# A change to a kernel

A Trainium2 kernel in Tile. Each change is traced through the code before it is run; then its result is given, and at the end why.

## The inputs

From the reference program:

~~~python
D_MODEL = 1024
BATCH = 1
SEQ = 1024
DEPTH = 1
DEC_BATCH = 8
DEC_SEQ = 8
PAST_LEN = 8192
PAGE_SIZE = 128
D_MIX = D_MODEL
A_HEADS = 4
A_WIDTH = D_MIX // 4
A_HEAD_DIM = A_WIDTH // A_HEADS
CHUNK = 128
B_WIDTH = D_MIX // 4
CONV_B = 3
C_WIDTH = D_MIX // 2
SSM_HEAD_DIM = 64
SSM_HEADS = C_WIDTH // SSM_HEAD_DIM
SSM_GROUPS = 2
SSM_HPG = SSM_HEADS // SSM_GROUPS
D_STATE = 128
CONV_C = 4
SSD_CHUNK = 128
SSM_CONV_DIM = C_WIDTH + 2 * SSM_GROUPS * D_STATE
D_FF = 4 * D_MODEL
EPS = 1e-5
D_IN = 2 * A_WIDTH + 3 * B_WIDTH + C_WIDTH + SSM_CONV_DIM + SSM_HEADS
kernel_name = "hybrid_chunkmlp_shortconv_ssd_decoder_step"
_drawn_inputs = setup_inputs
def setup_inputs(seed: int = 0) -> dict:
    key = jax.random.key(seed)
    ks = jax.random.split(key, 24)
    nrm = lambda k, shape, s: jax.random.normal(k, shape, jnp.float32) * s
    dt0 = jnp.exp(jax.random.uniform(ks[10], (DEPTH, SSM_HEADS), jnp.float32)
                  * (np.log(0.1) - np.log(0.001)) + np.log(0.001))
    return {
        "x_prompt": nrm(ks[0], (BATCH, SEQ, D_MODEL), 1.0),
        "x_sample": nrm(ks[1], (DEC_BATCH, DEC_SEQ, D_MODEL), 1.0),
        "state_conv": nrm(ks[2], (DEPTH, DEC_BATCH, CONV_B - 1, B_WIDTH), 0.5),
        "state_ssm_conv": nrm(ks[3], (DEPTH, DEC_BATCH, CONV_C - 1, SSM_CONV_DIM), 1.0),
        "state_ssm": nrm(ks[4], (DEPTH, DEC_BATCH, SSM_HEADS, SSM_HEAD_DIM, D_STATE), 0.1),
        "norm1": 1.0 + nrm(ks[5], (DEPTH, D_MODEL), 0.02),
        "w_in": nrm(ks[6], (DEPTH, D_MODEL, D_IN), D_MODEL ** -0.5),
        "w_s": nrm(ks[7], (DEPTH, A_HEADS, CHUNK, CHUNK), CHUNK ** -0.5),
        "b_s": nrm(ks[8], (DEPTH, A_HEADS, CHUNK), 0.1),
        "conv_w": nrm(ks[9], (DEPTH, CONV_B, B_WIDTH), CONV_B ** -0.5),
        "ssm_conv_w": nrm(ks[11], (DEPTH, CONV_C, SSM_CONV_DIM), CONV_C ** -0.5),
        "ssm_conv_b": nrm(ks[12], (DEPTH, SSM_CONV_DIM), 0.02),
        "dt_bias": dt0 + jnp.log(-jnp.expm1(-dt0)),
        "a_log": jnp.log(jax.random.uniform(ks[13], (DEPTH, SSM_HEADS), jnp.float32, 1.0, 16.0)),
        "d_skip": 1.0 + nrm(ks[14], (DEPTH, SSM_HEADS), 0.02),
        "ssm_norm": 1.0 + nrm(ks[15], (DEPTH, C_WIDTH), 0.02),
        "w_out": nrm(ks[16], (DEPTH, D_MIX, D_MODEL), D_MIX ** -0.5),
        "norm2": 1.0 + nrm(ks[17], (DEPTH, D_MODEL), 0.02),
        "w_ff1": nrm(ks[18], (DEPTH, D_MODEL, D_FF), D_MODEL ** -0.5),
        "w_ff2": nrm(ks[19], (DEPTH, D_FF, D_MODEL), D_FF ** -0.5),
        "final_norm": 1.0 + nrm(ks[20], (D_MODEL,), 0.02),
    }
def setup_inputs(seed=0):
    import zlib
    import numpy as np
    out = dict(_drawn_inputs(seed))
    spreads = {}
    factors = {'d_skip': 5.107, 'ssm_norm': 4.669, 'norm2': 3.635, 'final_norm': 8.776, 'b_s': 5.525}
    for name, (base, spread) in spreads.items():
        noise = np.random.default_rng([zlib.crc32(name.encode()), seed]).standard_normal(out[name].shape)
        drawn = base * np.exp(spread * noise) if base else spread * noise
        out[name] = __import__('jax').numpy.asarray(drawn.astype(out[name].dtype))
    for name, factor in factors.items():
        out[name] = (out[name] * factor).astype(out[name].dtype)
    return out
~~~

## The kernel

This version passes the check below. Parts that the changes do not touch are left out, as marked.

~~~python
import itertools
from contextlib import ExitStack
import concourse.bass as bass
import concourse.tile as tile
from concourse import mybir
F32 = mybir.dt.float32
F32R = mybir.dt.float32r
BF16 = mybir.dt.bfloat16
AF = mybir.ActivationFunctionType
ALU = mybir.AluOpType
PSUM = bass.MemoryType.PSUM
DRAM = bass.MemoryType.DRAM
P = 128
D = 1024
KT = D // P
SEQ = 1024
NB = 8
NJ = 8
TS = NB * NJ
T = SEQ + TS
L = 128
NC = SEQ // L
H = 8
HD = 64
NF = 32
EPS = 1e-5
CH = ((0, 364), (364, 364), (728, 360))
NH = T // 2
NQ = NH // 2
FB = 4
NFB = NF // FB
# ... lines 32 to 37 left out
NT = 4
NW = NQ // NT
NR = 32
PCOLS = {}
def _layout():
    o = 0
    for name, n in (("g1", 8), ("wdt", 64), ("eps", 1), ("ones", 128), ("dtb", 8), ("alog", 8), ("sconvw", 32),
                    ("sconvb", 8), ("ident", 128), ("tri", 128), ("btri", 64), ("btrid", 64),
                    ("bones", 64), ("bmask", 8), ("mask4", 4), ("cmask", 120), ("eye64", 64), ("eye2", 8), ("sst", 192),
                    ("convw", 6), ("cst", 32), ("dskip", 4), ("g2", 8), ("gf", 8), ("snorm", 4),
                    ("bs", 4), ("bss", 4), ("wst", 512), ("wsst", 256)):
        PCOLS[name] = (o, n)
        o += n
    return o
PC = _layout()
PC_A = PCOLS["eps"][0] + 1
PC_B = PCOLS["convw"][0]
PC_W = PCOLS["wst"][0]
HC = (0, 256, 1024)
N_WARM = 8
F_BG, F_CG, F_HB, F_Z, F_XS, F_B, F_C = 4, 6, 8, 10, 14, 18, 20
F_U, F_V = 0, 2
W_IN_ORDER = (F_B, F_B + 1, F_C, F_C + 1, F_XS, F_XS + 1, F_XS + 2, F_XS + 3, F_CG, F_HB, F_BG, F_CG + 1,
              F_HB + 1, F_BG + 1, F_Z, F_Z + 1, F_Z + 2, F_Z + 3, F_V, F_V + 1, F_U, F_U + 1)
def body(nc, tc, I, O):
    ctx = ExitStack()
    V, S, G, PE, SY = nc.vector, nc.scalar, nc.gpsimd, nc.tensor, nc.sync
    const = ctx.enter_context(tc.tile_pool(name="const", bufs=1))
    wstp = ctx.enter_context(tc.tile_pool(name="wstp", bufs=2))
    whlp = ctx.enter_context(tc.tile_pool(name="whlp", bufs=2))
    bigp = ctx.enter_context(tc.tile_pool(name="bigp", bufs=1))
    midp = ctx.enter_context(tc.tile_pool(name="midp", bufs=8))
    statp = ctx.enter_context(tc.tile_pool(name="statp", bufs=1))
    dram = ctx.enter_context(tc.tile_pool(name="dram", bufs=1, space=DRAM))
    cp = const.tile([P, PC_W], F32, name="cp")
    big = bigp.tile([P, KT * 2 * T], F32R, name="big")
    def C(name):
        o, n = PCOLS[name]
        return cp[:, o:o + n]
    def load_w(src):
        st = wstp.tile([P, 1024], F32, name="wst")
        SY.dma_start(out=st, in_=src)
        return st
    def split_w(st, cuts=(0, 1024), pool=None):
        w = (pool or whlp).tile([P, 2, 1024], F32R, name="whl")
        for a, b in zip(cuts, cuts[1:]):
            S.copy(out=w[:, 0, a:b], in_=st[:, a:b])
            V.tensor_tensor(out=w[:, 1, a:b], in0=st[:, a:b], in1=w[:, 0, a:b].bitcast(F32),
                            op=ALU.subtract)
        return w
    w_plan = [I["w_in"][f] for f in W_IN_ORDER] + [I["w_out"][f] for f in range(KT)] * 2
    w_st, w_sp = {}, {}
    w_pos = [0]
    def w_load(i):
        if i < len(w_plan) and i not in w_st:
            w_st[i] = load_w(w_plan[i])
    def w_split(i):
        if i < len(w_plan) and i not in w_sp:
            w_sp[i] = split_w(w_st[i], HC if i == 0 else (0, 1024))
    def next_w():
        i = w_pos[0]
        w_pos[0] += 1
        w_load(i)
        w_split(i)
        w_load(i + 1)
        w_split(i + 1)
        w_load(i + 2)
        return w_sp[i]
    def mm3(ps, w, k, xt, c0, n, start, stop):
        hi, lo = w[:, 0, k * P:(k + 1) * P], w[:, 1, k * P:(k + 1) * P]
        xh, xl = xt[:, 0, c0:c0 + n], xt[:, 1, c0:c0 + n]
        PE.matmul(ps[:, :n], hi, xh, start=start, stop=False)
        PE.matmul(ps[:, :n], lo, xh, start=False, stop=False)
        PE.matmul(ps[:, :n], hi, xl, start=False, stop=stop)
    def gemm_units(w, xts, ks, evac, hooks=(), first=None):
        for c, (c0, n) in enumerate(CH):
            ps = first if first is not None and c == 0 else gp.tile([P, 512], F32, name="gps", tag="g")
            for i, k in enumerate(ks):
                mm3(ps, w, k, xts[k], c0, n, i == 0, i == len(ks) - 1)
            if c < len(hooks):
                hooks[c]()
            evac(c, ps)
            yield
    def gemm(w, xts, ks, evac, hooks=(), first=None):
        for _ in gemm_units(w, xts, ks, evac, hooks, first):
            pass
    def gemm_k_outer(w, xts, ks, evac):
        pss = [gp.tile([P, 512], F32, name="gps", tag="g") for _ in CH]
        for i, k in enumerate(ks):
            for ps, (c0, n) in zip(pss, CH):
                mm3(ps, w, k, xts[k], c0, n, i == 0, i == len(ks) - 1)
        for c, ps in enumerate(pss):
            evac(c, ps)
    def rms_scale(psums, tp, ttag, ss, dst, nfeat, parts=True):
        if parts:
            hi = tp.tile([P, T], F32R, name="rhi", tag=ttag)
            lo = tp.tile([P, T], F32R, name="rlo", tag=ttag)
            S.copy(out=hi, in_=ss)
            V.tensor_tensor(out=lo, in0=ss, in1=hi.bitcast(F32), op=ALU.subtract)
            for ps, (c0, n) in zip(psums, CH):
                PE.matmul(ps[:, :n], ones, hi[:, c0:c0 + n], start=True, stop=False)
                PE.matmul(ps[:, :n], ones, lo[:, c0:c0 + n], start=False, stop=True)
        v = tp.tile([P, T], F32, name="rv", tag=ttag)
        t = tp.tile([P, T], F32, name="rt", tag=ttag)
        for ps, (c0, n) in zip(psums, CH):
            if not parts:
                PE.matmul(ps[:, :n], C("ones"), ss[:, c0:c0 + n], start=True, stop=True)
            S.activation(out=t[:, c0:c0 + n], in_=ps[:, :n], func=AF.Ln, bias=C("eps"),
                         scale=1.0 / nfeat)
            V.tensor_scalar(out=v[:, c0:c0 + n], in0=ps[:, :n], scalar1=1.0 / nfeat, scalar2=EPS,
                            op0=ALU.mult, op1=ALU.add)
        S.activation(out=dst, in_=t, func=AF.Exp, scale=-0.5)
        for c0, n in CH:
            cs = slice(c0, c0 + n)
            V.tensor_tensor(out=t[:, cs], in0=dst[:, cs], in1=dst[:, cs], op=ALU.mult)
            V.scalar_tensor_tensor(out=t[:, cs], in0=t[:, cs], scalar=-0.5, in1=v[:, cs],
                                   op0=ALU.mult, op1=ALU.mult)
            V.scalar_tensor_tensor(out=dst[:, cs], in0=t[:, cs], scalar=1.5, in1=dst[:, cs],
                                   op0=ALU.add, op1=ALU.mult)
    p1 = ExitStack()
    tmpp = p1.enter_context(tc.tile_pool(name="tmpp", bufs=2))
    cbp = p1.enter_context(tc.tile_pool(name="cbp", bufs=2))
    catp = p1.enter_context(tc.tile_pool(name="catp", bufs=2))
    sml = p1.enter_context(tc.tile_pool(name="sml", bufs=1))
    pps = ExitStack()
    gp = pps.enter_context(tc.tile_pool(name="gp", bufs=3, space=PSUM))
    ap = pps.enter_context(tc.tile_pool(name="ap", bufs=5, space=PSUM))
    ones = const.tile([P, P], F32R, name="onesr")
    def aslots():
        return [ap.tile([P, 512], F32, name="aps", tag="a") for _ in CH]
    ss = statp.tile([P, T], F32, name="ss")
    rstd = statp.tile([P, T], F32, name="rstd")
    wdt = sml.tile([P, KT, 32], F32, name="wdt")
    G.memset(wdt, 0.0)
    warm = tmpp.tile([P, 512], BF16, name="warm", tag="t")
    G.memset(warm, 0.0)
    wps = ap.tile([P, 512], F32, name="aps", tag="a")
    for i in range(N_WARM):
        PE.matmul(wps, warm[:, :P], warm, start=i == 0, stop=i == N_WARM - 1)
    xg = []
    xts = []
    for k in range(KT):
        xt = midp.tile([P, 1112], F32, name="xt", tag="mid")
        xts.append(xt)
        if k == 0:
            SY.dma_start(out=xt[:, :364], in_=I["xT"][k][:, :364])
            S.dma_start(out=cp[:, :PC_A], in_=I["cpack"][:, :PC_A])
            st0 = w_st[0] = wstp.tile([P, 1024], F32, name="wst")
# ... lines 186 to 194 left out
    def square(k):
        xt = xts[k][:, :T]
        S.activation(out=ss if k == 0 else xt, in_=xt, func=AF.Square)
    def add_square(k):
        if k > 0:
            V.tensor_tensor(out=ss, in0=ss, in1=xts[k][:, :T], op=ALU.add)
    V.tensor_tensor(out=wdt[:, :, 0:8], in0=C("wdt").rearrange("p (k m) -> p k m", m=8),
                    in1=C("g1").unsqueeze(2).broadcast_to([P, KT, 8]), op=ALU.mult)
    psd = ap.tile([P, 512], F32, name="aps", tag="a")
    DTQ = SEQ // 4
    def dt_products(k):
        parts = [(j, 0, DTQ, j * DTQ) for j in range(4)] + [(j, DTQ, 32, SEQ + 32 * j) for j in range(2)]
        for j, o, n, t in parts:
            PE.matmul(psd[32 * j:32 * j + 32, o:o + n], wdt[:, k], xts[k][:, t:t + n],
                      start=k == 0 and o == 0, stop=k == KT - 1, skip_group_check=True)
    for k in range(KT):
        xt = xts[k]
        dt_products(k)
        b = big[:, k * 2 * T:(k + 1) * 2 * T].rearrange("p (h t) -> p h t", h=2)
        g = C("g1")[:, k:k + 1]
        for a, e in (((0, 364), (364, T)) if k == 0 else ((0, T),)):
            if k > 2:
                S.activation(out=b[:, 0, a:e], in_=xt[:, a:e], func=AF.Identity, scale=g)
            else:
                V.tensor_scalar(out=b[:, 0, a:e], in0=xt[:, a:e], scalar1=g, scalar2=None, op0=ALU.mult)
        if k == 0:
            w_split(0)
        V.scalar_tensor_tensor(out=b[:, 1], in0=xt[:, :T], scalar=g, in1=b[:, 0].bitcast(F32),
                               op0=ALU.mult, op1=ALU.subtract)
        if k:
            square(k - 1)
        if k > 2:
            add_square(k - 2)
        xg.append(b)
    w_split(1)
    square(KT - 1)
    add_square(KT - 2)
    add_square(KT - 1)
    def evac_mul(c, ps, dst, rhs=None):
        rhs = rstd if rhs is None else rhs
        c0, n = CH[c]
        V.tensor_tensor(out=dst[:, c0:c0 + n], in0=ps[:, :n], in1=rhs[:, c0:c0 + n], op=ALU.mult)
    def pad_parts(buf, pad, src, c):
        c0, n = CH[c]
        if c < 2:
            return [(buf[:, pad + c0:pad + c0 + n], src[:, :n], lambda a: a[:, c0:c0 + n])]
        m, w = SEQ - c0, NJ + pad
        sb = buf[:, pad + SEQ:pad + SEQ + NB * w].rearrange("p (b w) -> p b w", w=w)
        rows = lambda a: a.rearrange("p (b w) -> p b w", w=NJ)
        return [(buf[:, pad + c0:pad + SEQ], src[:, :m], lambda a: a[:, c0:SEQ]),
                (sb[:, :, pad:], rows(src[:, m:n]), lambda a: rows(a[:, SEQ:T]))]
    def evac_pad(c, ps, buf, pad, rhs=None):
        rhs = rstd if rhs is None else rhs
        for o, i, tok in pad_parts(buf, pad, ps, c):
            V.tensor_tensor(out=o, in0=i, in1=tok(rhs), op=ALU.mult)
    S.copy(out=ones, in_=C("ones"))
    stC = sml.tile([P, 8, 27], F32, name="stC")
    xcS = sml.tile([P, 8, TS], F32, name="xcS")
    mids = {}
    def conv_c(i, buf):
        sb = buf[:, 3 + SEQ:].rearrange("p (b w) -> p b w", w=11)
        G.tensor_copy(out=stC[:, i, 0:3], in_=buf[:, SEQ:SEQ + 3])
        G.tensor_copy(out=stC[:, i, 3:27].rearrange("p (b w) -> p b w", w=3), in_=sb[:, :, 8:11])
        o = midp.tile([P, 1112], F32, name="xc", tag="mid")
        w = C("sconvw")[:, i * 4:i * 4 + 4]
        S.activation(out=o, in_=buf[:, 0:1112], func=AF.Identity, scale=w[:, 0:1],
                     bias=C("sconvb")[:, i:i + 1])
        for k in range(1, 4):
            V.scalar_tensor_tensor(out=o, in0=buf[:, k:k + 1112], scalar=w[:, k:k + 1], in1=o,
                                   op0=ALU.mult, op1=ALU.add)
        S.activation(out=o, in_=o, func=AF.Silu)
        G.tensor_copy(out=xcS[:, i].rearrange("p (b w) -> p b w", w=NJ),
                      in_=o[:, 1024:1112].rearrange("p (b w) -> p b w", w=11)[:, :, 3:11])
        mids[i] = o
    def new_buf(pad, prev):
        w = NJ + pad
        buf = cbp.tile([P, 1115], F32, name="cb", tag="cb")
        G.memset(buf[:, 0:pad], 0.0)
        G.tensor_copy(out=buf[:, pad + SEQ:pad + SEQ + NB * w].rearrange("p (b w) -> p b w", w=w)[:, :, 0:pad],
                      in_=prev.rearrange("p (b w) -> p b w", w=pad))
        return buf
    def proj_c(i, hooks=()):
        buf = new_buf(3, C("sst")[:, i * 24:(i + 1) * 24])
        gemm(next_w(), xg, range(KT), lambda c, ps: evac_pad(c, ps, buf, 3), hooks)
        conv_c(i, buf)
    ps0 = [gp.tile([P, 512], F32, name="gps", tag="g") for _ in CH]
    w0 = next_w()
    for k in range(KT):
        for h in range(2):
            for ps, (c0, n) in zip(ps0, CH):
                PE.matmul(ps[:, :n], w0[:, 0, k * P:(k + 1) * P], xg[k][:, h, c0:c0 + n],
                          start=k == 0 and h == 0, stop=k == KT - 1 and h == 1)
            if h == 0:
                for ps, (c0, n) in zip(ps0, CH):
                    PE.matmul(ps[:, :n], w0[:, 1, k * P:(k + 1) * P], xg[k][:, 0, c0:c0 + n],
                              start=False, stop=False)
    buf = new_buf(3, C("sst")[:, 4 * 24:5 * 24])
    for c in range(3):
        for o, i, tok in pad_parts(buf, 3, ps0[c], c):
            S.copy(out=o, in_=i)
    dtT = tmpp.tile([P, T], F32, name="dtT", tag="t")[:, :DTQ + 32]
    S.copy(out=dtT[:, :DTQ], in_=psd[:, :DTQ])
    S.copy(out=dtT[:64, DTQ:], in_=psd[:64, DTQ:DTQ + 32])
    buf5 = new_buf(3, C("sst")[:, 5 * 24:6 * 24])
    gemm(next_w(), xg, range(KT), lambda c, ps: evac_pad(c, ps, buf5, 3),
         first=ap.tile([P, 512], F32, name="aps", tag="a"), hooks=[lambda: rms_scale(aslots(), catp, "yb", ss, rstd, D, False)])
    for c in range(3):
        for o, i, tok in pad_parts(buf, 3, ps0[c], c):
            V.tensor_tensor(out=o, in0=o, in1=tok(rstd), op=ALU.mult)
    conv_c(4, buf)
    for j in range(4):
        r = slice(32 * j, 32 * j + 32)
        V.tensor_tensor(out=dtT[r, :DTQ], in0=dtT[r, :DTQ], in1=rstd[r, j * DTQ:(j + 1) * DTQ], op=ALU.mult)
        if j < 2:
            V.tensor_tensor(out=dtT[r, DTQ:], in0=dtT[r, DTQ:], in1=rstd[r, SEQ + 32 * j:SEQ + 32 * j + 32],
                            op=ALU.mult)
    conv_c(5, buf5)
    xb = sml.tile([P, 9, 8], F32, name="xb")
    ee = sml.tile([P, 9, 8], F32, name="ee")
    e2 = sml.tile([P, 9, 8], F32, name="e2")
    s2 = sml.tile([P, 9, 8], F32, name="s2")
    dt = sml.tile([P, 9, 8], F32, name="dt")
    av = sml.tile([P, 9, 8], F32, name="av")
    na = sml.tile([P, 8], F32, name="na")
    dpv = []
    def dt_tokens(cs):
        if not dpv:
            dps = ap.tile([P, 512], F32, name="aps", tag="a")
            dpv.append(dps[:, :72].rearrange("p (c h) -> p c h", h=8))
        for c in cs:
            if c < NC:
                o = 32 * (c // 2)
# ... lines 327 to 332 left out
    def softplus():
# ... lines 334 to 336 left out
        V.tensor_tensor(out=xb[:, 0:NC], in0=dpv[0][:, 0:NC], in1=bias8, op=ALU.add)
        V.tensor_tensor(out=xb[:TS, NC], in0=dpv[0][:TS, NC], in1=C("dtb")[:TS], op=ALU.add)
        S.activation(out=ee, in_=xb, func=AF.Abs)
        S.activation(out=ee, in_=ee, func=AF.Exp, scale=-1.0)
        V.tensor_scalar(out=e2, in0=ee, scalar1=2.0, scalar2=None, op0=ALU.add)
        V.reciprocal(out=e2, in_=e2)
        V.tensor_tensor(out=ee, in0=ee, in1=e2, op=ALU.mult)
        V.tensor_tensor(out=s2, in0=ee, in1=ee, op=ALU.mult)
        V.tensor_scalar(out=e2, in0=s2, scalar1=2.0 / 17, scalar2=2.0 / 15, op0=ALU.mult, op1=ALU.add)
        for q in (13, 11, 9, 7, 5, 3, 1):
            V.tensor_tensor(out=e2, in0=e2, in1=s2, op=ALU.mult)
            V.tensor_scalar(out=e2, in0=e2, scalar1=2.0 / q, scalar2=None, op0=ALU.add)
        V.tensor_tensor(out=e2, in0=e2, in1=ee, op=ALU.mult)
        V.scalar_tensor_tensor(out=dt, in0=xb, scalar=0.0, in1=e2, op0=ALU.max, op1=ALU.add)
        S.activation(out=na, in_=C("alog"), func=AF.Exp)
        V.tensor_scalar(out=na, in0=na, scalar1=-1.0, scalar2=None, op0=ALU.mult)
        V.tensor_tensor(out=av, in0=dt, in1=na.unsqueeze(1).broadcast_to([P, 9, 8]), op=ALU.mult)
    asm = sml.tile([TS, NB, 8], F32, name="asm")
    cum = sml.tile([P, 64], F32, name="cum")
    cumS = sml.tile([P, 8], F32, name="cumS")
    cumT = sml.tile([64, L], F32, name="cumT")
    cumTS = sml.tile([8, TS], F32, name="cumTS")
    scr = dram.tile([64, L], F32, name="scr")
    scrS = dram.tile([8, TS], F32, name="scrS")
    ecum = sml.tile([P, 64], F32, name="ecum")
    ecumS = sml.tile([P, 8], F32, name="ecumS")
    cd = sml.tile([P, 64], F32, name="cd")
    cdS = sml.tile([P, NB, 8], F32, name="cdS")
    dend = sml.tile([P, 64], F32, name="dend")
    dendS = sml.tile([TS, 8], F32, name="dendS")
    def cumsums():
        aP = av[:, 0:NC].rearrange("p c h -> p (c h)")
        aS = av[:TS, NC]
        V.tensor_tensor(out=asm, in0=aS.unsqueeze(1).broadcast_to([TS, NB, 8]),
                        in1=C("bmask")[:TS].unsqueeze(2).broadcast_to([TS, NB, 8]), op=ALU.mult)
        cps = ap.tile([P, 512], F32, name="aps", tag="a")
# ... lines 373 to 380 left out
        V.tensor_copy(out=cumT, in_=cps[:64, 256:384])
        V.tensor_copy(out=cumTS, in_=cps[:8, 384:448])
        V.tensor_copy(out=cum, in_=cps[:, 0:64])
        V.tensor_copy(out=cumS, in_=cps[:, 192:200])
        SY.dma_start(out=scr, in_=cumT)
        SY.dma_start(out=scrS, in_=cumTS)
        V.tensor_tensor(out=dend, in0=cps[:, 64:128], in1=cum, op=ALU.subtract)
        V.tensor_tensor(out=dendS, in0=cps[:TS, 200:208], in1=cumS[:TS], op=ALU.subtract)
# ... lines 389 to 393 left out
        S.activation(out=cdS, in_=cps[:, 128:192].rearrange("p (b h) -> p b h", h=8), func=AF.Exp)
    for i, hooks in ((6, [lambda: dt_tokens((0, 1, 2)), lambda: dt_tokens((3, 4, 5)), softplus]), (7, ()), (0, ()), (1, [cumsums]), (2, ()), (3, ())):
        proj_c(i, hooks)
    S.dma_start(out=O["stC"], in_=stC)
    stB = sml.tile([P, 2, 18], F32, name="stB")
    catB = []
    V.tensor_tensor(out=ss, in0=rstd, in1=rstd, op=ALU.mult)
    def proj_b(i):
        cg = tmpp.tile([P, T], F32, name="cg", tag="t")
        yield from gemm_units(next_w(), xg, range(KT),
                              lambda c, ps: evac_mul(c, ps, cg, ss))
        buf = new_buf(2, C("cst")[:, i * 16:(i + 1) * 16])
        yield from gemm_units(next_w(), xg, range(KT),
                              lambda c, ps: evac_pad(c, ps, buf, 2, cg))
        sb = buf[:, 2 + SEQ:2 + SEQ + 80].rearrange("p (b w) -> p b w", w=10)
        G.tensor_copy(out=stB[:, i, 0:2], in_=buf[:, SEQ:SEQ + 2])
        G.tensor_copy(out=stB[:, i, 2:18].rearrange("p (b w) -> p b w", w=2), in_=sb[:, :, 8:10])
        y = catp.tile([P, T], F32, name="yb", tag="yb")
        yield from gemm_units(next_w(), xg, range(KT),
                              lambda c, ps: evac_mul(c, ps, y))
        cv = cbp.tile([P, 1115], F32, name="cv", tag="cb")
        w = C("convw")[:, i * 3:i * 3 + 3]
        W = 1104
        S.activation(out=cv[:, :W], in_=buf[:, 0:W], func=AF.Identity, scale=w[:, 0:1])
        for k in range(1, 3):
            V.scalar_tensor_tensor(out=cv[:, :W], in0=buf[:, k:k + W], scalar=w[:, k:k + 1],
                                   in1=cv[:, :W], op0=ALU.mult, op1=ALU.add)
        V.tensor_tensor(out=y[:, :SEQ], in0=y[:, :SEQ], in1=cv[:, :SEQ], op=ALU.mult)
        V.tensor_tensor(out=y[:, SEQ:].rearrange("p (b w) -> p b w", w=NJ),
                        in0=y[:, SEQ:].rearrange("p (b w) -> p b w", w=NJ),
                        in1=cv[:, SEQ:SEQ + 80].rearrange("p (b w) -> p b w", w=10)[:, :, 2:10],
                        op=ALU.mult)
        catB.append(y)
    p2 = ExitStack()
    ssd = p2.enter_context(tc.tile_pool(name="ssd", bufs=2))
    hT = ssd.tile([P, 512], F32, name="hT", bufs=1)
    ident = C("ident")
    def hp(a):
        return a.rearrange("p (h e) -> p h e", e=HD)
    def bc(a, n):
        return a.unsqueeze(2).broadcast_to([a.shape[0], a.shape[1], n])
    def ssd_front(n, xsrc, bsrc, csrc, dtc, dendc, cumc, dec, mask):
        xps = ap.tile([P, 512], F32, name="aps", tag="a")
        for i in range(4):
            PE.transpose(xps[:n, i * P:(i + 1) * P], xsrc(i), ident)
        bps = ap.tile([P, 512], F32, name="aps", tag="a")
# ... lines 440 to 442 left out
        xdt = ssd.tile([P, 512], F32, name="xdt", tag="xdt")
        V.tensor_tensor(out=hp(xdt)[:n], in0=hp(xps)[:n], in1=bc(dtc, HD), op=ALU.mult)
        xw = ssd.tile([P, 512], F32, name="xw", tag="xw")
        V.tensor_tensor(out=hp(xw)[:n], in0=hp(xdt)[:n], in1=bc(dendc, HD), op=ALU.mult)
        bt = ssd.tile([P, 256], F32, name="bt", tag="bt")
        S.copy(out=bt[:n], in_=bps[:n, 0:256])
        cbm = ssd.tile([P, 2 * L], F32, name="cbm", bufs=1)
        V.tensor_tensor(out=cbm[:n, :2 * n].rearrange("p (g t) -> p g t", t=n),
                        in0=bps[:n, 256:256 + 2 * n].rearrange("p (g t) -> p g t", t=n),
                        in1=mask.unsqueeze(1).broadcast_to([n, 2, n]), op=ALU.mult)
# ... lines 453 to 460 left out
    def ssd_y(n, dec, xdt):
        yps = ap.tile([P, 512], F32, name="aps", tag="a")
        for h in range(H):
            PE.matmul(yps[:n, h * HD:(h + 1) * HD], dec[:, h], xdt[:n, h * HD:(h + 1) * HD],
                      start=True, stop=True)
        return yps
    def ssd_back(n, yt, xsrc, dst):
        tps = ap.tile([P, 512], F32, name="aps", tag="a")
        for i in range(4):
            PE.matmul(tps[:, i * n:(i + 1) * n], yt[:, i * P:(i + 1) * P], C("eye64"), start=True, stop=True)
        for i in range(4):
            V.scalar_tensor_tensor(out=dst(i), in0=xsrc(i), scalar=C("dskip")[:, i:i + 1],
                                   in1=tps[:, i * n:(i + 1) * n], op0=ALU.mult, op1=ALU.add)
    def stages_chunk(c):
# ... lines 475 to 477 left out
        def front():
            dec = ssd.tile([P, 8, L], F32, name="dec", tag="dec")
            SY.dma_start(out=dec.rearrange("p h t -> p (h t)"),
                         in_=scr[hs].rearrange("h t -> (h t)").partition_broadcast(P))
            if c:
                cd_ = st["c"] = ssd.tile([P, 8, L], F32, name="cdec", tag="cdec")
                S.activation(out=cd_, in_=dec, func=AF.Exp)
                for g in range(2):
                    e = cd_[:, 4 * g:4 * g + 4]
                    V.tensor_tensor(out=e, in0=e, in1=mids[6 + g][:, tk].unsqueeze(1).broadcast_to([P, 4, L]),
                                    op=ALU.mult)
            st["f"] = ssd_front(L, lambda i: mids[i][:, tk], lambda g: mids[4 + g][:, tk],
                                lambda g: mids[6 + g][:, tk], dt[:, c], dend[:, hs], cum[:, hs],
                                dec, C("tri"))
        def middle():
            xw, bt, dec, xdt = st["f"]
            yps = ap.tile([P, 512], F32, name="aps", tag="a")
            terms = [(xdt, dec)] + ([(hT, st["c"])] if c else [])
            for i in range(4):
                for n, (w, m) in enumerate(terms):
                    for hh in range(2):
                        h = 2 * i + hh
                        PE.matmul(yps[hh * HD:(hh + 1) * HD, i * L:(i + 1) * L], w[:, h * HD:(h + 1) * HD], m[:, h],
                                  start=i == 0 and n == 0, stop=n == len(terms) - 1, skip_group_check=True)
            sps = ap.tile([P, 512], F32, name="aps", tag="a")
            for g in range(2):
# ... lines 504 to 517 left out
    def stages_sample():
        st = {}
        def front():
            dec = ssd.tile([P, 8, L], F32, name="dec", tag="dec")[:TS, :, :TS]
            SY.dma_start(out=dec, in_=scrS.rearrange("h t -> (h t)").partition_broadcast(TS).rearrange(
                "p (h t) -> p h t", t=TS))
            xw, bt, _, xdt = ssd_front(TS, lambda i: xcS[:, i], lambda g: xcS[:, 4 + g],
                                       lambda g: xcS[:, 6 + g], dt[:TS, NC], dendS, cumS[:TS], dec,
                                       C("btri")[:TS])
            yps = ssd_y(TS, dec, xdt)
            yt = ssd.tile([TS, 512], F32, name="ytS", bufs=1)
            S.copy(out=yt, in_=yps[:TS])
            bx = ssd.tile([P, 2, 768], F32R, name="bx", bufs=1)
            for src, n, tag, div, o in ((bt, 256, "xw", 1, 0), (xw, 512, "hh", 2, 256)):
                hl = ssd.tile([P, 2, n], F32R, name="hl", tag=tag, bufs=2 if tag == "xw" else 1)[:TS]
# ... lines 533 to 539 left out
            ch = ssd.tile([P, 2, 2, TS], F32R, name="ch", bufs=1)
# ... lines 541 to 543 left out
        def batch(b):
            def run():
                if b == 0:
                    st["o"] = ap.tile([P, 512], F32, name="aps", tag="a")
                ops = st["o"]
                h0 = ssd.tile([P, 512], F32, name="h0", tag="h0", bufs=2)
                SY.dma_start(out=h0, in_=I["h0"][b])
                hh = ssd.tile([P, 2, 512], F32R, name="hh", tag="hh", bufs=1)
                S.copy(out=hh[:, 0], in_=h0)
                G.tensor_tensor(out=hh[:, 1], in0=h0, in1=hh[:, 0].bitcast(F32), op=ALU.subtract)
                cm = ssd.tile([P, 2, 2 * TS], F32R, name="cm", bufs=1)
# ... lines 555 to 558 left out
                for g in range(2):
                    e = slice(g * 256, (g + 1) * 256)
                    PE.matmul(ops[:, e], cm[:, g], hh[:, 0, e], start=b == 0 and g == 0, stop=False,
                              skip_group_check=True)
                    PE.matmul(ops[:TS, e], cm[:, g, :TS], hh[:, 1, e], start=False,
                              stop=b == NB - 1 and g == 1, skip_group_check=True)
                q = b // 4
                bm = ssd.tile([P, 256], F32R, name="bm", bufs=1)
                V.tensor_scalar(out=bm, in0=st["bx"][:, q, :256].bitcast(F32), scalar1=C("mask4")[:, b % 4:b % 4 + 1],
                                scalar2=None, op0=ALU.mult)
                sps = ap.tile([P, 512], F32, name="aps", tag="a")
                for g in range(2):
# ... lines 571 to 576 left out
        def back():
            yo = ssd.tile([P, 512], F32, name="yo", tag="xdt")
            V.tensor_tensor(out=hp(yo), in0=hp(st["o"]), in1=bc(ecumS, HD), op=ALU.mult)
            V.tensor_tensor(out=yo[:TS], in0=yo[:TS], in1=st["yt"], op=ALU.add)
            ssd_back(TS, yo, lambda i: xcS[:, i], lambda i: mids[i][:, SEQ:T])
        return [front] + [batch(b) for b in range(NB)] + [back]
    cs = [stages_chunk(c) for c in range(NC)]
    sm = stages_sample()
    order = [sm[0], cs[0][0], cs[1][0]]
    for c in range(NC):
        order.append(cs[c][1])
        order.append(sm[c + 1])
        if c + 2 < NC:
            order.append(cs[c + 2][0])
    order.append(sm[-1])
    zs = []
    def proj_z(i):
        z = tmpp.tile([P, T], F32, name="z", tag="t")
        yield from gemm_units(next_w(), xg, range(KT),
                              lambda c, ps: evac_mul(c, ps, z))
        S.activation(out=z, in_=z, func=AF.Silu)
        zs.append(z)
    def gate(i):
        y = mids[i][:, :T]
        V.tensor_tensor(out=y, in0=y, in1=zs[i], op=ALU.mult)
        if i == 0:
            S.activation(out=ss, in_=y, func=AF.Square)
        else:
            sq = tmpp.tile([P, T], F32, name="sq", tag="t")
            S.activation(out=sq, in_=y, func=AF.Square)
            V.tensor_tensor(out=ss, in0=ss, in1=sq, op=ALU.add)
    def chain(*gens):
        for g in gens:
            yield from g
# ... lines 611 to 627 left out
    am = p3.enter_context(tc.tile_pool(name="am", bufs=1))
    rstc = am.tile([P, T], F32, name="rstc")
    def norm_c():
        rms_scale(aslots(), tmpp, "t", ss, rstc, 512)
        for i in range(4):
            y = mids[i][:, :T]
            V.scalar_tensor_tensor(out=y, in0=y, scalar=C("snorm")[:, i:i + 1], in1=rstc,
                                   op0=ALU.mult, op1=ALU.mult)
    cw = am.tile([P, PC - PC_W], F32, name="cw")
    SY.dma_start(out=cw, in_=I["cpack"][:, PC_W:])
    wm = am.tile([P, 4, L], F32, name="wm")
    V.tensor_tensor(out=wm, in0=cw[:, :4 * L].rearrange("p (h t) -> p h t", t=L),
                    in1=C("tri").unsqueeze(1).broadcast_to([P, 4, L]), op=ALU.mult)
    wms = am.tile([TS, 4, TS], F32, name="wms")
    V.tensor_tensor(out=wms, in0=cw[:TS, 4 * L:].rearrange("p (h t) -> p h t", t=TS),
                    in1=C("btri")[:TS].unsqueeze(1).broadcast_to([TS, 4, TS]), op=ALU.mult)
    vt = am.tile([P, NC, 256], F32, name="vt")
    vts = am.tile([TS, 256], F32, name="vts")
    sT = am.tile([P, NC, 256], F32, name="sT")
    sTs = am.tile([TS, 256], F32, name="sTs")
    vs = []
    def proj_v(i, hooks):
        v = midp.tile([P, 1112], F32, name="v", tag="mid")
        gemm(next_w(), xg, range(KT), lambda c, ps: evac_mul(c, ps, v), hooks)
        S.activation(out=v[:, :T], in_=v[:, :T], func=AF.Gelu)
        vs.append(v)
    def turn(i):
        v = vs[i]
        for q in range(2):
            tps = ap.tile([P, 512], F32, name="aps", tag="a")
            for c in range(4):
                PE.transpose(tps[:, c * P:(c + 1) * P], v[:, (4 * q + c) * L:(4 * q + c + 1) * L], ident)
            S.copy(out=vt[:, 4 * q:4 * q + 4, i * P:(i + 1) * P],
                   in_=tps.rearrange("p (c e) -> p c e", e=P))
        tps = ap.tile([P, 512], F32, name="aps", tag="a")
        PE.transpose(tps[:TS, :P], v[:, SEQ:T], ident)
        S.copy(out=vts[:, i * P:(i + 1) * P], in_=tps[:TS, :P])
    def mix(i):
        for hh in range(2):
            h = 2 * i + hh
            es = slice(h * HD, (h + 1) * HD)
            mps = ap.tile([P, 512], F32, name="aps", tag="a")
# ... lines 670 to 673 left out
            mps = ap.tile([P, 512], F32, name="aps", tag="a")
            PE.matmul(mps[:TS, :HD], wms[:, h], vts[:, es], start=True, stop=True)
            S.activation(out=sTs[:, es], in_=mps[:TS, :HD], func=AF.Identity,
                         bias=C("bss")[:TS, h:h + 1])
    proj_v(0, [lambda: None] * 2 + [norm_c])
    proj_v(1, [lambda: None, lambda: turn(0), lambda: mix(0)])
    def half(t, k):
        o = (t * KT + k) * 2 * NH
        return big[:, o:o + 2 * NH].rearrange("p (h n) -> p h n", h=2)
    def split_cat(j, src):
        for t in range(2):
            b, s = half(t, j), src[:, t * NH:(t + 1) * NH]
            S.copy(out=b[:, 0], in_=s)
            V.tensor_tensor(out=b[:, 1], in0=s, in1=b[:, 0].bitcast(F32), op=ALU.subtract)
    us = []
    for i in range(2):
        u = midp.tile([P, 1112], F32, name="u", tag="mid")
        evac = lambda c, ps: evac_mul(c, ps, u)
        if i == 0:
            gemm(next_w(), xg, range(KT), evac, [lambda: None, lambda: turn(1), lambda: mix(1)])
            S.dma_start(out=O["v_p"], in_=vt[:, NC - 1])
            S.dma_start(out=O["v_s"], in_=vts)
        else:
            gemm_k_outer(next_w(), xg, range(KT), evac)
            for j, src in ((2, catB[0]), (3, catB[1]), (4, mids[0]), (5, mids[1]), (6, mids[2]),
                           (7, mids[3])):
                split_cat(j, src[:, :T])
        S.activation(out=u[:, :T], in_=u[:, :T], func=AF.Gelu)
        for q in range(2):
            tps = ap.tile([P, 512], F32, name="aps", tag="a")
# ... lines 704 to 707 left out
        tps = ap.tile([P, 512], F32, name="aps", tag="a")
        PE.transpose(tps[:, :TS], sTs[:, i * P:(i + 1) * P], ident[:TS, :TS])
        V.tensor_tensor(out=u[:, SEQ:T], in0=u[:, SEQ:T], in1=tps[:, :TS], op=ALU.mult)
        us.append(u)
    for i in range(2):
        split_cat(i, us[i][:, :T])
# ... lines 714 to 716 left out
    qp = p4.enter_context(tc.tile_pool(name="qp", bufs=12))
    wrp = p4.enter_context(tc.tile_pool(name="wrp", bufs=5))
    wh2 = p4.enter_context(tc.tile_pool(name="wh2", bufs=1))
    sm = p4.enter_context(tc.tile_pool(name="sm", bufs=1))
    xcd = dram.tile([7, P, 4 * 2 * NH], F32, name="xcd")
    def qtile(name, dtype=F32):
        return qp.tile([P, T], dtype, name=name, tag="q")
    S.activation(out=rstd[:, 0:1], in_=C("ones")[:, 0:1], func=AF.Sqrt)
    x1 = []
    def load_x1(f):
        xr = midp.tile([P, 1112], F32, name="x1", tag="mid")
        SY.dma_start(out=xr[:, :T], in_=I["xT"][f])
        x1.append(xr)
    load_x1(0)
    load_x1(1)
    korder = (2, 3, 4, 5, 6, 7, 0, 1)
    def proj_out(t, f):
        w = next_w()
        if t == 0 and f + 2 < KT:
            load_x1(f + 2)
        pss = [gp.tile([P, 512], F32, name="gps", tag="g") for _ in range(2)]
# ... lines 738 to 753 left out
    def token_sums(ps, parts, n):
        for h, a in enumerate(parts):
            for j in range(n):
                token_sum(ps, a, j, h == 0 and j == 0, h == len(parts) - 1 and j == n - 1)
    def token_sum(ps, a, j, start, stop):
        PE.matmul(ps[:NW, j * NR:(j + 1) * NR], a[:, j * NW:(j + 1) * NW], C("ones")[:, 0:NR], start=start, stop=stop,
                  skip_group_check=True)
    def token_rsqrt(ps, n):
        r = sm.tile([NW, 2 * NT], F32, name="rcr", tag="rcr", bufs=3)[:, :n]
        v, t, u = (ps[:NW, 2 * NT * (NR + k):][:, :n] for k in range(3))
        ps = ps[:NW, :n * NR].rearrange("p (n k) -> p n k", k=NR)[:, :, 0]
        S.activation(out=r, in_=ps, func=AF.Sqrt, bias=C("eps")[:NW], scale=1.0 / D)
        S.activation(out=v, in_=ps, func=AF.Identity, bias=C("eps")[:NW], scale=1.0 / D)
        V.reciprocal(out=r, in_=r)
        V.scalar_tensor_tensor(out=t, in0=r, scalar=-0.5, in1=v, op0=ALU.mult, op1=ALU.mult)
        V.tensor_tensor(out=u, in0=r, in1=t, op=ALU.mult)
        V.scalar_tensor_tensor(out=r, in0=u, scalar=1.5, in1=r, op0=ALU.add, op1=ALU.mult)
        return r
    def rsqrt_tokens(ps, parts, n):
        token_sums(ps, parts, n)
        return token_rsqrt(ps, n)
    def spread(bps, r):
        for j in range(r.shape[1]):
            PE.matmul(bps[:, j * NW:(j + 1) * NW], r[:, j:j + 1].broadcast_to([NW, P]), C("ident")[:NW, :NW],
                      start=True, stop=True)
    def two(a):
        return a.rearrange("p (c n) -> p c n", c=2)
    CQ = (slice(0, NQ), slice(NQ, NH))
    xq = {}
    def norm_quarter(b, t, r):
        xq[b, t] = [qtile("xq").rearrange("p (k n) -> p k n", k=2) for _ in range(2)]
        cs = slice(t * NH, (t + 1) * NH)
        for k in range(4):
            f = 4 * b + k
            V.scalar_tensor_tensor(out=two(xq[b, t][k // 2][:, k % 2]), in0=two(x1[f][:, cs]),
                                   scalar=C("g2")[:, f:f + 1], in1=r, op0=ALU.mult, op1=ALU.mult)
    def split(hi, lo, src, sign=1.0):
        if sign == 1.0:
            S.copy(out=hi, in_=src)
            V.tensor_tensor(out=lo, in0=src, in1=hi.bitcast(F32), op=ALU.subtract)
        else:
            S.activation(out=hi, in_=src, func=AF.Identity, scale=sign)
            V.scalar_tensor_tensor(out=lo, in0=src, scalar=sign, in1=hi.bitcast(F32),
                                   op0=ALU.mult, op1=ALU.subtract)
    XS = 4 * 2 * NH
    def xslot(n):
        o = n % 3 * XS
        return big[:, o:o + XS]
    def xview(n):
        return xslot(n).rearrange("p (k h n) -> p k h n", k=4, h=2)
    def form(j, x11, x12, x21, x22, op):
        if j == 6:
            op(ALU.subtract, x12, x22, x12)
            op(ALU.add, x11, x11, x12)
        elif j == 5:
            op(ALU.subtract, x11, x11, x22)
            return x11
        elif j == 4:
            op(ALU.subtract, x12, x11, x21)
            return x12
        return {1: x11, 2: x21, 3: x22, 6: x11, 7: x12}[j]
    def op(o, out, a, b):
        V.tensor_tensor(out=out, in0=a, in1=b, op=o)
    def first_operand(n):
        j = ORDER0[n]
        v = xview(n)
        for i in range(2):
            x11, x12, x21, x22 = (xq[q][i] if q in xq else None for q in ((0, 0), (0, 1), (1, 0), (1, 1)))
            src = form(j, x11, x12, x21, x22, op)
            d = v[:, 2 * i:2 * i + 2]
            split(d[:, :, 0], d[:, :, 1], src, -1.0 if j == 6 else 1.0)
        SY.dma_start(out=xcd[j - 1], in_=xslot(n).bitcast(F32))
    XSEQ = ORDER0 + ORDER1[2:] + ORDER1 * (NFB - 3) + LAST_ORDER1
    def load_operand(n):
        if 7 <= n < len(XSEQ):
            SY.dma_start(out=xslot(n).bitcast(F32), in_=xcd[XSEQ[n] - 1])
    raw, whl = {}, {}
    QS = {"11": 0, "12": 1, "21": 2, "22": 3}
    LAST2 = 14 * NFB - 7
    WSEQ = [0, 1, 14, 15, *range(2, 14), *range(16, 14 * NFB)]
    def ahead(n, k):
        i = WSEQ.index(n) + k
        if i < len(WSEQ):
            prep(WSEQ[i])
    def order(hb):
        if hb >= 2 * NFB - 2:
            return LAST_ORDER2 if hb % 2 else LAST_ORDER1
        return ORDER2 if hb % 2 else ORDER1 if hb else ORDER0
    def load_q(hb, q):
        if hb < 2 * NFB:
            pool, tag = (wrp, "wr") if q in ("11", "21") or hb == 0 else (wstp, "wst")
            t = raw[hb, q] = pool.tile([P, 1024], F32, name="wq", tag=tag)
            SY.dma_start(out=t, in_=I["w1" if hb % 2 == 0 else "w2"][hb // 2, QS[q]])
    def wsums(hb, s2=True):
        a11, a21, a22 = (raw[hb, q] for q in ("11", "21", "22"))
        if (hb, "s1") not in raw:
            s1 = raw[hb, "s1"] = wrp.tile([P, 1024], F32, name="ws", tag="wr")
# ... lines 851 to 858 left out
        V.tensor_tensor(out=raw[hb, "s2"], in0=a11, in1=s1, op=ALU.add)
    def wsum4(hb):
        if (hb, "s4") not in raw:
            raw[hb, "s4"] = qtile("ws")[:, :1024] if hb == 0 else raw[hb, "11"]
            V.tensor_tensor(out=raw[hb, "s4"], in0=raw[hb, "12"], in1=raw[hb, "s2"], op=ALU.add)
        return raw[hb, "s4"]
# ... lines 865 to 887 left out
        first, second = ("22", "12") if hb == 2 * NFB - 2 else ("12", "22")
# ... lines 889 to 893 left out
    def mm_tile(o, w, xv, ks, m, cs, start):
        for k in range(ks):
            hi, lo = (w[h][:, (m * ks + k) * P:(m * ks + k + 1) * P] for h in range(2))
            xh, xl = (xv[k][:, h, cs] for h in range(2))
            PE.matmul(o, hi, xh, start=start and k == 0, stop=False, skip_group_check=True)
            PE.matmul(o, lo, xh, start=False, stop=False, skip_group_check=True)
            PE.matmul(o, hi, xl, start=False, stop=k == ks - 1, skip_group_check=True)
# ... lines 901 to 904 left out
    for f in range(KT):
# ... lines 906 to 909 left out
        if f == 0:
            r0 = rsqrt_tokens(ap.tile([P, 512], F32, name="aps", tag="a"), [ss[:, :NH]], 2 * NT)
        elif f == 1:
            for c in range(2):
                ps = ap.tile([P, 512], F32, name="aps", tag="a")
# ... lines 915 to 924 left out
    ppb = p4.enter_context(tc.tile_pool(name="ppb", bufs=2, space=PSUM))
    ppa_stack = ExitStack()
    ppa = ppa_stack.enter_context(tc.tile_pool(name="ppa", bufs=2, space=PSUM))
    turns = itertools.cycle((ppa, ppb))
    def bank(pool=None):
        return (pool or next(turns)).tile([P, 2, 512], F32, name="ps", tag="ps")
    acc = []
    early, early_q = {}, []
    for q in ("11", "12"):
        early_q.append(wstp.tile([P, 1024], F32, name="wq", tag="wst"))
        SY.dma_start(out=early_q[-1], in_=I["w1"][1, QS[q]])
    def early_products():
        ps = [bank() for _ in range(2)]
# ... lines 938 to 950 left out
    def ff1(i):
# ... lines 952 to 955 left out
        def pair(name):
            t = qtile(name)
            return t.rearrange("p (m n) -> p m n", m=2)
        def copy_out(name, ps):
            t = f[name] = pair("f" + name)
            for m in range(2):
                if i == 1:
                    V.tensor_tensor(out=two(t[:, m]), in0=two(early["p1"][:, m]), in1=ps[m][:, :, :NQ], op=ALU.add)
                else:
                    S.copy(out=two(t[:, m]), in_=ps[m][:, :, :NQ])
        def add_in(name, ps):
            t = f[name]
            for m in range(2):
                V.tensor_tensor(out=two(t[:, m]), in0=two(t[:, m]), in1=ps[m][:, :, :NQ], op=ALU.add)
        def relu2(name, sign, dve=False):
            t = f[name]
            if dve:
                V.scalar_tensor_tensor(out=t, in0=t, scalar=0.0, in1=t, op0=ALU.max, op1=ALU.mult)
            else:
                S.activation(out=t, in_=t, func=AF.Relu, scale=sign)
                S.activation(out=t, in_=t, func=AF.Square)
# ... lines 977 to 1069 left out
    def row(a, t, m, cs=slice(0, NH)):
        return x1[4 * a + m][:, t * NH + cs.start:t * NH + cs.stop]
    def u2(m):
        return acc[m // 2][:, m % 2]
    def fslot(n):
        if n % 4 < 2:
            o = 3 * XS + n % 2 * (XS // 2)
            return fviews(o)
        return [qtile("fo", F32R).rearrange("p (h n) -> p h n", h=2) for _ in range(2)]
    def fviews(o):
        v = big[:, o:o + XS // 2].rearrange("p (k h n) -> p k h n", k=2, h=2)
        return [v[:, k] for k in range(2)] + [v]
    def ff2_operand(f, j, dst):
        src = form(j, *(f.get(q) for q in ("11", "12", "21", "22")), op)
        split_f(dst, src, slice(0, NH), -1.0 if j == 6 else 1.0)
    def operand(i, f, pos):
        if pos < 7 and pos not in f["fo"]:
            f["fo"][pos] = fslot(7 * i + pos)
            ff2_operand(f, order(2 * i + 1)[pos], f["fo"][pos])
    def split_f(dst, src, cs, sign):
        if len(dst) > 2:
            split(dst[2][:, :, 0, cs], dst[2][:, :, 1, cs], src, sign)
        else:
            for k in range(2):
                split(dst[k][:, 0, cs], dst[k][:, 1, cs], src[:, k], sign)
    INTO = {1: (0, 0, ALU.add), 7: (1, 1, ALU.subtract), 4: (1, 0, ALU.subtract), 2: (0, 0, ALU.add),
# ... lines 1096 to 1140 left out
    def ff2_last(f):
        fo = f["fo"]
        fo[6] = f["op22"]
        def last(pos):
            operand(NFB - 1, f, pos)
        def put(j, m, ps, cs):
            a, t, o = INTO[j]
            d = row(a, t, m, cs)
            if ps.shape[-1] != d.shape[-1]:
                d = two(d)
            op(o, d, d, ps)
# ... lines 1152 to 1165 left out
        ET = mybir.EngineType
        with tc.manual_schedule(engines={ET.PE, ET.DVE, ET.Activation, ET.Pool}):
            last_products(fo, put)
    def last_products(fo, put):
# ... lines 1170 to 1181 left out
        pq = p4.enter_context(tc.tile_pool(name="pq", bufs=4, space=PSUM))
        def one():
            return pq.tile([P, 512], F32, name="p1", tag="pc")
# ... lines 1185 to 1187 left out
        def tile(c, j, m):
            ps = ca[m][:, :NQ]
            mm_tile(ps, whl[LAST2 + LAST_ORDER2.index(j)], fo[LAST_ORDER2.index(j)], 2, m, CQ[c], j == 5)
            put(j, m, ps, CQ[c])
            square(2 + c, (m + 4 if j == 5 else m,))
# ... lines 1193 to 1240 left out
    HALF = {0: slice(0, NH), 2: slice(NH, NH + NQ), 3: slice(NH + NQ, T)}
    def width(ci):
        return HALF[ci].stop - HALF[ci].start
    def square(ci, fs):
        n = width(ci)
        per = T // n
        for f in fs:
            if f % per == 0:
                sqs[ci, f // per] = qtile("sq").rearrange("p (f n) -> p f n", n=n)
            S.activation(out=sqs[ci, f // per][:, f % per], in_=x1[f][:, HALF[ci]], func=AF.Square)
    def sq_of(ci, f):
        per = T // width(ci)
        return sqs[ci, f // per][:, f % per]
    def add_up(ci, fs):
        s = sums[ci] = ss[:, HALF[ci]]
        for f in fs:
            if f == 5:
                G.tensor_tensor(out=s, in0=sq_of(ci, 4), in1=sq_of(ci, 5), op=ALU.add)
            elif f not in (3, 4):
                G.tensor_tensor(out=s, in0=s, in1=sq_of(ci, f), op=ALU.add)
    def add_in(ci, f, g):
        V.tensor_tensor(out=sq_of(ci, f), in0=sq_of(ci, f), in1=sq_of(ci, g), op=ALU.add)
    def rms_mm(ci, ps):
        token_sums(ps, [sums[ci]] + [sq_of(ci, f) for f in ((2, 3) if ci == 3 else (3,))], NT)
    def spread_to(ci, ps):
        spread(ps, rs[ci])
        S.copy(out=rstd[:, HALF[ci]], in_=ps[:, :NQ])
        scs[ci] = rstd[:, HALF[ci]], ps[:, :NQ]
    def yo_of(ci, f):
        per = T // width(ci)
        if (ci, f // per) not in yos:
            yos[ci, f // per] = qtile("yo").rearrange("p (f n) -> p f n", f=per)
        return yos[ci, f // per][:, f % per]
    def weigh(ci, fs):
        for f in fs:
            S.activation(out=yo_of(ci, f), in_=x1[f][:, HALF[ci]], func=AF.Identity, scale=C("gf")[:, f:f + 1])
# ... lines 1277 to 1304 left out
_OUTS = {
# ... lines 1306 to 1308 left out
def _pack(np, v):
    f = np.float32
    cp = np.zeros((P, PC), f)
    def put(name, a, rows=P):
        o, n = PCOLS[name]
        cp[:rows, o:o + n] = np.asarray(a, f).reshape(rows, n)
    def feat(a):
        return a.reshape(-1, P).T
# ... lines 1317 to 1333 left out
    put("mask4", np.tile(blk[:32, :32:NJ], (4, 1)))
    put("cmask", np.kron(np.arange(15) == 7, np.ones((P, NJ), f)))
    put("eye64", np.tile(np.eye(TS, dtype=f), (2, 1)))
# ... lines 1337 to 1345 left out
    put("bss", np.tile(v["b_s"][0][:, :NJ].T, (NB, 1)), TS)
# ... lines 1347 to 1353 left out
def kernel(**inputs):
# ... lines 1355 to 1358 left out
    def tiles(w):
        k, m = w.shape
        return np.ascontiguousarray(
            w.reshape(k // P, P, m // P, P).transpose(2, 1, 0, 3).reshape(m // P, P, k))
# ... lines 1363 to 1375 left out
    I = {k: nc.dram_tensor(k, a.shape, F32, kind="ExternalInput").ap() for k, a in ins.items()}
    O = {k: nc.dram_tensor(k, s, F32, kind="ExternalOutput").ap() for k, s in _OUTS.items()}
# ... lines 1378 to 1397 left out
~~~

## The check

Each version is built for the chip and then run in the instruction-level simulator with its race detector on. The run must end, and the outputs must be finite and agree with the reference within bounds. A version can fail by a data race, a semaphore race, a deadlock, NaN or inf, wrong values, a read of memory that it has not written, or a refusal by the build. The simulator fills memory that was never written with NaN and refuses most reads of bytes that still belong to an earlier tile. Tile gives a tile its slot at its first write; tiles of one tag take their slots in the order in which the code first writes them, while other ready work may be reordered; a deadlock over slots is found when the kernel is built. The race detector takes semaphore waits and drains, with what follows from them, as order. Queue order serves between TensorE's matmuls and transposes, except in the row-tile case below; on another engine it does not order a compute instruction's write after an earlier compute instruction's read, whatever the distance. It also counts as data races, when nothing orders them, two engines on one PSUM bank and 32-partition quadrant, reads included; two matmuls from different row tiles of one tiling mode into one bank and quadrant; and two Pool instructions in which different Q7 cores both read or both write the same 16 partitions, the cores being counted from each operand's start partition. A wait on an engine's compute instruction covers its earlier compute instructions. Most reads of SBUF or PSUM bytes last written under another tensor's name are refused, padding included.

## Change 1, to the kernel above

~~~diff
--- before.py
+++ after.py
@@ -223,13 +223,11 @@
                                op0=ALU.mult, op1=ALU.subtract)
         if k:
             square(k - 1)
-        if k > 2:
-            add_square(k - 2)
         xg.append(b)
     w_split(1)
     square(KT - 1)
-    add_square(KT - 2)
-    add_square(KT - 1)
+    for k in range(KT):
+        add_square(k)
     def evac_mul(c, ps, dst, rhs=None):
         rhs = rstd if rhs is None else rhs
         c0, n = CH[c]
@@ -297,17 +295,17 @@
     S.copy(out=dtT[:64, DTQ:], in_=psd[:64, DTQ:DTQ + 32])
     buf5 = new_buf(3, C("sst")[:, 5 * 24:6 * 24])
     gemm(next_w(), xg, range(KT), lambda c, ps: evac_pad(c, ps, buf5, 3),
-         first=ap.tile([P, 512], F32, name="aps", tag="a"), hooks=[lambda: rms_scale(aslots(), catp, "yb", ss, rstd, D, False)])
-    for c in range(3):
-        for o, i, tok in pad_parts(buf, 3, ps0[c], c):
-            V.tensor_tensor(out=o, in0=o, in1=tok(rstd), op=ALU.mult)
-    conv_c(4, buf)
+         first=ap.tile([P, 512], F32, name="aps", tag="a"), hooks=[lambda: None, lambda: rms_scale(aslots(), catp, "yb", ss, rstd, D, False)])
     for j in range(4):
         r = slice(32 * j, 32 * j + 32)
         V.tensor_tensor(out=dtT[r, :DTQ], in0=dtT[r, :DTQ], in1=rstd[r, j * DTQ:(j + 1) * DTQ], op=ALU.mult)
         if j < 2:
             V.tensor_tensor(out=dtT[r, DTQ:], in0=dtT[r, DTQ:], in1=rstd[r, SEQ + 32 * j:SEQ + 32 * j + 32],
                             op=ALU.mult)
+    for c in range(3):
+        for o, i, tok in pad_parts(buf, 3, ps0[c], c):
+            V.tensor_tensor(out=o, in0=o, in1=tok(rstd), op=ALU.mult)
+    conv_c(4, buf)
     conv_c(5, buf5)
     xb = sml.tile([P, 9, 8], F32, name="xb")
     ee = sml.tile([P, 9, 8], F32, name="ee")
~~~

### Trace

1. The hunks, in order.
 - Hunk 1a, in the `for k in range(KT)` loop: drops `if k > 2: add_square(k - 2)`. It touches `ss` and `xts` (tag "mid", 8 slots), on VectorE.
 - Hunk 1b, after the loop: `add_square(6)` and `add_square(7)` become `for k in range(KT): add_square(k)`.
 - Hunk 2a, the second projection: `hooks` goes from one entry, `rms_scale`, to two, `lambda: None` and then `rms_scale`. It touches `rstd`, `buf5`, the `first` bank (tag "a") and `aslots()`.
 - Hunk 2b: the `ps0`/`buf` scaling and `conv_c(4, buf)` move below the `dtT` scaling. They touch `buf`, `dtT`, `rstd`, `mids[4]`.

2. Hunk 1: does `ss` still hold the sum of all eight squares, each added once? Before: k=3..7 in the loop gave `add_square(1)` to `add_square(5)`, and 6 and 7 followed. After: k=0 is skipped by `if k > 0`, and k=1..7 are added. The terms and their order are the same. `square(0)` writes `ss` in loop trip k=1. `square(7)` is written before the new loop. Every operand `xts[k][:, :T]` therefore holds its square in program order before it is added, and Tile tracks the cross-engine dependency. The sum closes by `square(KT - 1)` standing above the loop.

3. Hunk 1: slots of tag "mid". Eight `xt` tiles fill eight slots. The next tile of that tag is `xc` in `conv_c(4, buf)`, which is first written after the last `add_square(7)` in program order. The releases come later, but none depends on the `xc` write. No cycle arises here. `dt_products(k)` and the `b` split read `xts[k]` before `square(k)` overwrites it, as the loop order still has `square(k - 1)` in trip k.

4. Hunk 2a: the hook placement in `gemm_units`. For each c the body is: take `ps`, run `mm3` over eight k, then `if c < len(hooks): hooks[c]()`, then `evac(c, ps)`.
 - Old, c=0: `hooks[0]` is `rms_scale(aslots(), catp, "yb", ss, rstd, D, False)`. It writes `rstd` across all 1088 columns, and `evac(0, ps)` follows.
 - New, c=0: `hooks[0]` is `lambda: None`, and `evac(0, ps)` runs straight after it.
 - New, c=1: `hooks[1]` is `rms_scale`, then `evac(1, ps)`.
 - New, c=2: `2 < len(hooks)` is false, then `evac(2, ps)`.

5. What does `evac(0, ps)` read? It is `evac_pad(0, ps, buf5, 3)` with `rhs=None`, so `rhs = rstd`. `pad_parts` with c=0 takes the branch `c < 2` and gives one piece: out `buf5[:, 3:367]`, in `ps[:, :364]`, tok `a[:, 0:364]`. The instruction is `V.tensor_tensor(out=o, in0=i, in1=tok(rhs), op=ALU.mult)`, with in1 `rstd[:, 0:364]`.

6. Who has written `rstd[:, 0:364]` by then? The tile is created by `rstd = statp.tile([P, T], F32, name="rstd")`, in a pool with `bufs=1`, and the call writes nothing. Printed code between there and this gemm:
 - the loop writes `big`, `ss`, `xts`;
 - `w0 = next_w()` and its matmuls write `ps0`;
 - its evacuation is `S.copy(out=o, in_=i)`, with no `rstd`;
 - `dtT` is filled by two `S.copy` instructions from `psd`.

 The first writer is `S.activation(out=dst, in_=t, func=AF.Exp, scale=-0.5)` inside `rms_scale`, now traced in c=1. Lines 186 to 194 are left out, in the loading loop. `ss` is not complete there, so nothing could give `rstd` its value at that point; an incidental write there cannot be excluded from print, but the one visible purpose of the tile starts in `rms_scale`.

7. Could scheduling rescue the read? Dependencies come from program order: the c=0 read precedes the Exp write, so Tile would treat the later write as following the read. The read cannot be made to wait for it. The read thus meets a tile with no write behind it, even without a slot when it is reached.

8. Hunk 2a, PSUM slots of tag "a" (5): `psd`, `first` and three `aslots()` make five. `first` is now evacuated before the hook and `psd` is copied before the gemm. Tag "g" has 3 slots, held by `ps0`. The c=1 tile needs `ps0[0]`, whose readers `S.copy` come before it. The moved multiplication reads `buf`, not `ps0`. That pressure is no greater than before.

9. Hunk 2b: `dtT[r]` and `buf` are disjoint, and both read `rstd` after `rms_scale`. `conv_c(4, buf)` still follows the scaling of `buf` and still precedes `conv_c(5, buf5)`, so "mid" and "cb" tiles keep their order. Plain reordering, with no effect on values.

10. Weighing: the reordered sums, the slots and the moved block hold. The read of `rstd[:, 0:364]` in `evac_pad(0, ...)` comes ahead of every printed write of that tile, on any schedule. The expected failure is a read of memory never written, reported by the build or the simulator. NaN in `buf5`, flowing through `conv_c(5)`, would be its consequence if the read were let through, and ranks behind it.

Verdict before the run: it reads memory that it has not written, or goes out of bounds (chance of passing: 2 in 100).

### Result

The version read memory that it had not written, or went out of bounds.

~~~text
RuntimeError: Attempt to read data for sbuf tensor rstd_97 (id: 10) accessed memory that's uninitialized
~~~

## Trying a fix

Steps 4 to 6 found this fault: the uninitialized tensor rstd_97 is the statp tile `rstd`, read over columns 0 to 363 by `evac_pad(0, ...)` before `rms_scale` in `hooks[1]`. The repair puts that evacuation after the scale, and keeps the hook at c=1.

~~~diff
--- before.py
+++ after.py
@@ -295,6 +295,10 @@
     S.copy(out=dtT[:64, DTQ:], in_=psd[:64, DTQ:DTQ + 32])
     buf5 = new_buf(3, C("sst")[:, 5 * 24:6 * 24])
-    gemm(next_w(), xg, range(KT), lambda c, ps: evac_pad(c, ps, buf5, 3),
-         first=ap.tile([P, 512], F32, name="aps", tag="a"), hooks=[lambda: None, lambda: rms_scale(aslots(), catp, "yb", ss, rstd, D, False)])
+    first5 = ap.tile([P, 512], F32, name="aps", tag="a")
+    def scale_then_first():
+        rms_scale(aslots(), catp, "yb", ss, rstd, D, False)
+        evac_pad(0, first5, buf5, 3)
+    gemm(next_w(), xg, range(KT), lambda c, ps: evac_pad(c, ps, buf5, 3) if c else None,
+         first=first5, hooks=[lambda: None, scale_then_first])
     for j in range(4):
         r = slice(32 * j, 32 * j + 32)
~~~

`evac_pad(0, first5, buf5, 3)` now follows the last writes of `rstd`, and c=1 and c=2 are evacuated after them too. `first5` stays live through the hook, as in the passing version: with three `aslots()` and the already copied `psd` that makes at most five banks of tag "a". The c=1 tile needs only `ps0[0]`, which `S.copy` has read. A fault in the moved sums or scaling, hidden so far, is the remaining risk and looks small. Chance of passing: 93 in 100.

The patched version passed the check.

The run confirms that the deferred evacuation cures the fault and that hunks 1 and 2b pass together with it; no hunk was tested alone, and the patched version was not run on a chip. `rms_scale` stays at c=1, as the change wanted. Given up is the evacuation of chunk 0 in its own pass: `first5` stays held through the c=1 products and the hook. No other printed place needs the same mend.

## Why change 1 failed

The rule comes from the code and the check: for most reads, this multiply's included, a tile must be written in program order before it is read, since a dependency that Tile draws from the accesses does not point to a later write. Before the change, `rms_scale` was `hooks[0]`, and `gemm_units` runs `hooks[c]()` before `evac(c, ps)`.

A chip would be harmed too: the multiply would take whatever bytes lie in the slot of `rstd`, and the first 364 token columns of `buf5`, which feed `conv_c(5, buf5)`, would be scaled by them. Not run on a chip.

The trace in hindsight. Step 5, with step 6, decided it. The failing result settles step 6's doubt over the left-out lines of the loading loop: they do not initialise what was read. It also bears out step 7, that scheduling does not rescue the read.

Steps 3 and 9 hold. Step 8's count of five tag "a" banks, `psd`, `first` and three from `aslots()`, does not mention `wps`, the first tile of that tag; the printed code only writes it, in the warm-up matmuls before `psd`, so its slot can be reused and the count stands. In the patched version `first5` is again held through the hook, as `first` was before the change, and the count of five still covers it.

To carry over. When a hook that produces a tile is moved to a later pass of a loop whose evacuation reads that tile, run the first pass by hand and check that each evacuation before the hook no longer needs it.
